# A change to a kernel

A Trainium2 kernel in Tile. Each change is traced through the code before it is run; then its result is given, and at the end why.

## The inputs

From the reference program:

~~~python
D_MODEL = 1024
BATCH = 1
SEQ = 512
DEPTH = 2
DEC_BATCH = 8
DEC_SEQ = 8
PAST_LEN = 4096
PAGE_SIZE = 128
N_RET_HEADS = 8
RET_DK = 64
RET_DV = 128
RET_QK = N_RET_HEADS * RET_DK
RET_V = N_RET_HEADS * RET_DV
RET_CHUNK = 128
ROPE_BASE = 10000.0
CONF_W = 512
CONF_K = 31
SC_W = 512
SC_K = 3
N_BRANCH = 3
D_FF = 2816
IN_COLS = 2 * RET_QK + 2 * RET_V + 2 * CONF_W + 3 * SC_W + N_BRANCH * D_MODEL
N_ADA = 9
kernel_name = "hybrid_retention_conformer_shortconv_step"
_drawn_inputs = setup_inputs
def setup_inputs(seed: int = 0) -> dict:
    key = jax.random.key(seed)
    ks = iter(jax.random.split(key, 64))
    f32 = jnp.float32
    def nrm(shape, scale):
        return jax.random.normal(next(ks), shape, f32) * scale
    def gain(shape):
        return 1.0 + 0.1 * jax.random.normal(next(ks), shape, f32)
    D, L = D_MODEL, DEPTH
    return {
        "x_prompt": nrm((BATCH, SEQ, D), 1.0),
        "x_sample": nrm((DEC_BATCH, DEC_SEQ, D), 1.0),
        "c_prompt": nrm((BATCH, D), 1.0),
        "c_sample": nrm((DEC_BATCH, D), 1.0),
        "state_ret": nrm((L, DEC_BATCH, N_RET_HEADS, RET_DK, RET_DV), 1.0),
        "state_conf": nrm((L, DEC_BATCH, CONF_K - 1, CONF_W), 1.0),
        "state_sconv": nrm((L, DEC_BATCH, SC_K - 1, SC_W), 1.0),
        "w_ada": nrm((L, D, N_ADA * D), 0.5 * D ** -0.5),
        "b_ada": nrm((L, N_ADA * D), 0.01),
        "g_ffn1": gain((L, D)),
        "w1_a": nrm((L, D, D_FF), D ** -0.5),
        "w3_a": nrm((L, D, D_FF), D ** -0.5),
        "w2_a": nrm((L, D_FF, D), D_FF ** -0.5),
        "g_mix": gain((L, D)),
        "w_in": nrm((L, D, IN_COLS), D ** -0.5),
        "b_gate": nrm((L, N_BRANCH * D), 0.01),
        "ret_gn_g": gain((L, RET_V)),
        "w_ret_out": nrm((L, RET_V, D), RET_V ** -0.5),
        "conf_conv_w": nrm((L, CONF_K, CONF_W), CONF_K ** -0.5),
        "conf_conv_b": nrm((L, CONF_W), 0.01),
        "conf_ln_g": gain((L, CONF_W)),
        "conf_ln_b": nrm((L, CONF_W), 0.01),
        "w_conf_out": nrm((L, CONF_W, D), CONF_W ** -0.5),
        "sc_conv_w": nrm((L, SC_K, SC_W), SC_K ** -0.5),
        "w_sc_out": nrm((L, SC_W, D), SC_W ** -0.5),
        "w_o": nrm((L, D, D), D ** -0.5),
        "g_ffn2": gain((L, D)),
        "w1_b": nrm((L, D, D_FF), D ** -0.5),
        "w3_b": nrm((L, D, D_FF), D ** -0.5),
        "w2_b": nrm((L, D_FF, D), D_FF ** -0.5),
        "g_final": gain((D,)),
    }
def setup_inputs(seed=0):
    import zlib
    import numpy as np
    out = dict(_drawn_inputs(seed))
    spreads = {}
    factors = {'b_gate': 8.0,
     'ret_gn_g': 3.646,
     'conf_conv_b': 8.0,
     'conf_ln_g': 3.451,
     'conf_ln_b': 31.484,
     'g_ffn2': 2.883}
    for name, (base, spread) in spreads.items():
        noise = np.random.default_rng([zlib.crc32(name.encode()), seed]).standard_normal(out[name].shape)
        drawn = base * np.exp(spread * noise) if base else spread * noise
        out[name] = __import__('jax').numpy.asarray(drawn.astype(out[name].dtype))
    for name, factor in factors.items():
        out[name] = (out[name] * factor).astype(out[name].dtype)
    return out
~~~

## The kernel

This version passes the check below. Parts that the changes do not touch are left out, as marked.

~~~python
from collections import deque
import numpy as np
import concourse.bass as bass
import concourse.tile as tile
from concourse import mybir
F32 = mybir.dt.float32
F32R = mybir.dt.float32r
I32 = mybir.dt.int32
AF = mybir.ActivationFunctionType
ALU = mybir.AluOpType
PSUM = bass.MemoryType.PSUM
L, D, S, NB, TS = 2, 1024, 512, 8, 8
H, DK, DV = 8, 64, 128
FT = 22
GROUPS = ((0, 6), (6, 8), (14, 8))
HB = 288
NT = 576
NP1 = S - HB
KC = 31
RAW, WB, AHEAD, ADA = 3, 5, 4, 12
POOLK = ((3, 6), (1, 3, 5, 7))
AT = 2
TAPS = 3, 2, 4
SLOTS, TEMPS = 38, 12
V_ADA, V_G1, V_GM, V_G2, V_BG, V_GN, V_CW, V_CB, V_LG, V_LB, V_SW = np.cumsum(
    [0, 72, 8, 8, 8, 24, 8, 124, 4, 4, 4]).tolist()
NV = V_SW + 12
SH1, SC1, GT1, SH2, SC2, GT2, SH3, SC3, GT3 = range(9)
C_MASK, C_SMASK, C_QT, C_KD, C_KDS, C_CD, C_BM, C_BM2, C_ID = np.cumsum(
    [0, 1024, 256, 512, 8, 8, 4, 64, 8]).tolist()
NC = C_ID + 128
T_Q, T_K, T_G, T_CA, T_CB, T_SB, T_SC, T_SX, T_GL = 0, 4, 8, 16, 20, 24, 28, 32, 36
def go(g, n):
    for _ in range(n):
        next(g, None)
def whole(g):
    while True:
        try:
            next(g)
        except StopIteration as e:
            return e.value
class Trunk:
    def __init__(self, nc, tc, d, o, ctx):
        self.nc, self.tc, self.d, self.o = nc, tc, d, o
        pool = lambda name, **k: ctx.enter_context(tc.tile_pool(name=name, **k))
        self.cp = pool("const", bufs=1)
        self.wp = pool("weights", bufs=1)
        self.sp = pool("slots", bufs=SLOTS)
        self.tp = pool("temps", bufs=TEMPS)
        self.pp = pool("psum", bufs=1, space=PSUM)
        self.dp = pool("dram", bufs=1, space=bass.MemoryType.DRAM)
        self.n = 0
        self.steps = []
        self.spare = set()
        self.bg = deque()
        self.rate, self.taps = 1, 3
        self.later = []
        self.hold = True
        self.ada_sb = None
    def name(self, s):
        self.n += 1
        return f"{s}{self.n}"
    def slot(self, shape, dt=F32, what="s"):
        return self.sp.tile(shape, dt, tag="s", name=self.name(what))
    def temp(self, shape, dt=F32, what="t"):
        return self.tp.tile(shape, dt, tag="t", name=self.name(what))
    def lin(self, n=512):
        return self.pp.tile([128, n], F32, tag="lin", bufs=5, name=self.name("pl"))
    def mis(self, n=512):
        return self.pp.tile([128, n], F32, tag="mis", bufs=3, name=self.name("pm"))
    def source(self, key):
        kind, l, *r = key
        a = self.d[kind][l]
        if kind in ("w2a", "w2b"):
            m, g = r
            f, n = GROUPS[g]
            return a[m][:, f * 128:(f + n) * 128], n * 128
        for i in r:
            a = a[i]
        return a, 1024
    def start(self):
        self.keys = [k for ks, _ in self.steps for k in ks]
        self.at = {k: i for i, k in enumerate(self.keys)}
        assert len(self.at) == len(self.keys)
        self.order = np.cumsum([k[0] not in ("ada", "do") for k in self.keys]).tolist()
        self.raw, self.late, self.split = deque(), deque(), {}
        self.n_dma = self.held = self.whole = self.live = self.cur = 0
    def rest(self):
        while self.late:
            lo, t, hi = self.late.popleft()
            self.nc.vector.tensor_sub(lo, t, hi.bitcast(F32))
    def pump(self, later=False):
        nc = self.nc
        while True:
            went = False
            if self.n_dma < len(self.keys) and self.keys[self.n_dma][0] == "do":
                getattr(self, self.keys[self.n_dma][1])()
                self.n_dma += 1
                went = True
            elif self.n_dma < len(self.keys) and self.keys[self.n_dma][0] == "ada":
                if self.whole < ADA and self.n_dma <= self.cur + 2 * ADA:
                    key = self.keys[self.n_dma]
                    self.split[key] = self.slot([128, 512], what="ada")
                    nc.sync.dma_start(self.split[key], self.source(key)[0])
                    self.n_dma += 1
                    self.whole += 1
                    went = True
            elif self.n_dma < len(self.keys) and self.held < RAW:
                src, n = self.source(self.keys[self.n_dma])
                t = self.wp.tile([128, 1024], F32, tag="raw", bufs=RAW, name=self.name("raw"))
                nc.sync.dma_start(t[:, :n], src)
                self.raw.append((self.n_dma, t, n))
                self.n_dma += 1
                self.held += 1
                went = True
            if self.raw and not self.hold and self.order[self.raw[0][0]] <= self.order[self.cur] + AHEAD:
                key = self.keys[self.raw[0][0]]
                spare = key in self.spare
                if spare or self.live < WB:
                    _, t, n = self.raw.popleft()
                    if spare:
                        w = [[self.slot([128, 512], F32R, "w") for _ in range(2)] for _ in range(2)]
                    else:
                        w = [[self.wp.tile([128, 1024], F32R, tag=x, bufs=WB, name=self.name(x))] for x in ("hi", "lo")]
                        self.live += 1
                    for i, (hi, lo) in enumerate(zip(*w)):
                        c = slice(512 * i, 512 * i + (512 if spare else n))
                        m = c.stop - c.start
                        nc.scalar.copy(hi[:, :m], t[:, c])
                        self.late.append((lo[:, :m], t[:, c], hi[:, :m]))
                    if not later:
                        self.rest()
                    self.split[key] = w
                    self.held -= 1
                    went = True
            if not went:
                return
    def use(self, key, later=False):
        self.cur = max(self.cur, self.at[key])
        self.pump(later)
        return self.split[key]
    def free(self, key):
        if key[0] == "ada":
            self.whole -= 1
        elif key not in self.spare:
            self.live -= 1
        del self.split[key]
    def tick(self):
        self.pump()
        self.ada_done()
        later, self.later = self.later, []
        for fn in later:
            fn()
        for _ in range(self.rate):
            if not self.bg:
                return
            try:
                next(self.bg[0])
            except StopIteration:
                self.bg.popleft()
    def drain(self):
        while self.bg:
            try:
                next(self.bg[0])
            except StopIteration:
                self.bg.popleft()
    def three(self, ps, w, kk, x, half, first, last):
        mm = self.nc.tensor.matmul
        i, at = divmod(kk, 8 // len(w[0]))
        hi, lo = w[0][i], w[1][i]
        c = slice(at * 128, (at + 1) * 128)
        t = slice(half * HB, (half + 1) * HB)
        mm(ps[:, :HB], hi[:, c], x[0][:, t], start=first, stop=False)
        mm(ps[:, :HB], hi[:, c], x[1][:, t], start=False, stop=False)
        mm(ps[:, :HB], lo[:, c], x[0][:, t], start=False, stop=last)
    def run(self, w, xs, half, k0=0, at=None, hook=None):
        ps = self.lin(HB)
        for i, x in enumerate(xs):
            self.three(ps, w, k0 + i, x, half, i == 0, i == len(xs) - 1)
            if i == at:
                hook()
        return ps
    def split_act(self, hi, lo, src, bias=None):
        nc = self.nc
        nc.scalar.copy(hi, src)
        nc.vector.tensor_sub(lo, src, hi.bitcast(F32))
    def setup(self):
        nc, cp, d = self.nc, self.cp, self.d
        self.cc = cp.tile([128, C_ID], F32, name="cc")
        self.vec = cp.tile([128, L * NV + 8], F32, name="vec")
        self.ones = cp.tile([128, 128], F32, name="ones")
        self.one512 = cp.tile([128, 128], F32, name="one512")
        self.cs = cp.tile([128, 8, 32], F32, name="cs")
        self.hh = cp.tile([128, 8, NT], F32R, name="hh")
        self.hl = cp.tile([128, 8, NT], F32R, name="hl")
        self.ada = [cp.tile([128, 72, 9], F32, name=f"ada{l}") for l in range(L)]
        self.h = [(self.hh[:, k], self.hl[:, k]) for k in range(8)]
        c = self.temp([128, 72])
        nc.sync.dma_start(c, d["c"])
        nc.gpsimd.memset(self.cs, 0.0)
        nc.gpsimd.memset(self.ones, 1.0)
        nc.gpsimd.memset(self.one512, 1.0 / 512)
        self.x = []
        for k in range(8):
            t = self.slot([128, S], what="x")
            nc.scalar.dma_start(t[:, :HB], d["x"][k][:, :HB])
            self.x.append(t)
        self.xs = self.slot([128, 8, 64], what="xs")
        self.ident = cp.tile([128, 128], F32, name="ident")
        nc.gpsimd.dma_start(self.vec, d["vec"])
        nc.gpsimd.dma_start(self.ident, d["const"][:, C_ID:C_ID + 128])
        nc.scalar.activation(self.cs[:, :, 0:9], c[:].rearrange("p (k n) -> p k n", n=9), AF.Silu)
    def more_x(self):
        self.nc.sync.dma_start(self.xs, self.d["xs"])
        for k in range(8):
            self.nc.sync.dma_start(self.x[k][:, HB:], self.d["x"][k][:, HB:])
    def v(self, l, at, n):
        return self.vec[:, l * NV + at:l * NV + at + n]
    def ada_unit(self, l, b, k):
        nc = self.nc
        if k == 0:
            self.ada_done()
            self.ps_ada = self.mis(256)
        for i in range(2):
            key = ("ada", l, b, k, i)
            w = self.use(key)
            c, r = k // 4, 2 * (k % 4) + i
            for j in range(4):
                nc.tensor.matmul(self.ps_ada[32 * j:32 * j + 32, 128 * c:128 * c + 128], self.cs[:, r],
                                 w[:, 128 * j:128 * j + 128], start=(r == 0), stop=(r == 7))
            self.free(key)
        if k == 7:
            self.ada_sb = l, b, self.temp([128, 256])
            nc.vector.tensor_copy(self.ada_sb[2], self.ps_ada)
    def ada_done(self):
        if not self.ada_sb:
            return
        nc = self.nc
        l, b, sb = self.ada_sb
        self.ada_sb = None
        pt = self.mis(256)
        for j in range(2):
            nc.tensor.transpose(pt[:, j * 128:(j + 1) * 128], sb[:, j * 128:(j + 1) * 128], self.ident)
        pv = pt[:].rearrange("p (h j r) -> p j h r", h=2, j=4)
        for s, k, i, n in (((SH1, 4 * b, 0, 4), (SC1, 4 * b, 4, 4)) if b < 2 else ((b, 0, 0, 8),)):
            at = 8 * s + k
            out = self.ada[l][:, at:at + n, :]
            bias = self.v(l, V_ADA + at, n)
            nc.vector.tensor_add(out.rearrange("p (j h) c -> p j h c", h=2), pv[:, i // 2:(i + n) // 2, :, 0:9],
                                 bias.rearrange("p (j h) -> p j h", h=2)[:, :, :, None]
                                 .broadcast_to([128, n // 2, 2, 9]))
            if s in (SC1, SC2, SC3):
                g = self.v(l, {SC1: V_G1, SC2: V_GM, SC3: V_G2}[s] + k, n)
                nc.vector.scalar_tensor_tensor(out, out, 1.0, g[:, :, None].broadcast_to([128, n, 9]),
                                               ALU.add, ALU.mult)
            elif s in (GT1, GT3):
                nc.vector.tensor_scalar_mul(out, out, 0.5)
    def rsqrt(self, v, n):
        nc = self.nc
        y = self.temp([128, n])
        t = self.temp([128, n])
        p = v.shape[0]
        y, t = y[:p], t[:p]
        nc.vector.tensor_scalar(y.bitcast(I32), v.bitcast(I32), 1, None, ALU.logical_shift_right)
        yield
        nc.vector.tensor_scalar(y.bitcast(I32), y.bitcast(I32), -1, 0x5F3759DF, ALU.mult, ALU.add)
        yield
        for _ in range(3):
            nc.vector.tensor_mul(t, y, y)
            yield
            nc.vector.scalar_tensor_tensor(t, t, -0.5, v, ALU.mult, ALU.mult)
            yield
            nc.vector.scalar_tensor_tensor(y, t, 1.5, y, ALU.add, ALU.mult)
            yield
        return y
    def stats(self, ssq, half, n, eps):
        nc = self.nc
        ps = self.mis(8)
        for j in range(3):
            a = half * HB + 96 * j
            nc.tensor.matmul(ps[:96, j:j + 1], ssq[:, a:a + 96], self.ones[:, 0:1], start=True, stop=True)
        yield
        v = self.temp([128, 3])
        nc.vector.tensor_scalar(v[:96], ps[:96, 0:3], 1.0 / n, eps, ALU.mult, ALU.add)
        yield
        y = yield from self.rsqrt(v[:96], 3)
        dg = self.temp([128, 3, 96])
        nc.vector.tensor_mul(dg[:96], self.ident[:96, None, 0:96].broadcast_to([96, 3, 96]),
                             y[:, :, None].broadcast_to([96, 3, 96]))
        return dg
    def spread(self, dg):
        ps = self.mis(HB)
        for j in range(3):
            self.nc.tensor.matmul(ps[:, 96 * j:96 * j + 96], self.ones[:96, :], dg[:96, j],
                                  start=True, stop=True)
        return ps
    def new_norm(self):
        self.ssq = self.slot([128, NT], what="ssq")
    def square(self, m, half, pool=False):
        nc = self.nc
        out = self.ssq[:, half * HB:(half + 1) * HB]
        to = out if m == 0 else self.temp([128, HB])[:]
        for a, b, x in ((0, HB, self.x[m][:, :HB]),) if half == 0 else (
                (0, NP1, self.x[m][:, HB:]), (NP1, HB, self.xs[:, m])):
            if pool:
                nc.gpsimd.tensor_mul(to[:, a:b], x, x)
            else:
                nc.scalar.activation(to[:, a:b], x, AF.Square)
        add = (nc.gpsimd if pool else nc.vector).tensor_add
        return (lambda: add(out, out, to)) if m else (lambda: None)
    def mods(self, l, sh, ps, half, early=False):
        nc = self.nc
        a = self.ada[l]
        n = HB if half == 0 else NP1
        c = slice(half * HB, half * HB + n)
        def halves(k, t):
            s = a[:, 8 * sh + k, 0:1]
            hi = self.hh[:, k, c]
            nc.scalar.activation(hi, t, AF.Identity, bias=s)
            if k not in POOLK[half]:
                nc.vector.scalar_tensor_tensor(self.hl[:, k, c], t, s, hi.bitcast(F32), ALU.add, ALU.subtract)
            else:
                z = self.temp([128, HB])[:, :n]
                nc.scalar.activation(z, t, AF.Identity, bias=s)
                nc.gpsimd.tensor_sub(self.hl[:, k, c], z, hi.bitcast(F32))
        before = None
        for k in range(8):
            t = self.temp([128, HB])[:, :n]
            g = a[:, 8 * (sh + 1) + k, 0:1]
            nc.vector.scalar_tensor_tensor(t, self.x[k][:, c], g, ps[:, :n], ALU.mult, ALU.mult)
            if before:
                halves(*before)
            before = k, t
            if k == 3 and early:
                halves(*before)
                before = None
            if k < 7:
                yield
        halves(*before)
        yield
    def mod_sample(self, l, sh, ps, k0=0, n=8):
        nc = self.nc
        a = self.ada[l]
        r = self.temp([128, 64])
        nc.scalar.copy(r, ps[:, NP1:HB])
        t = self.slot([128, n, 64])
        nc.gpsimd.tensor_mul(t, self.xs[:, k0:k0 + n], r[:, None, :].broadcast_to([128, n, 64]))
        tv = t[:].rearrange("p k (b t) -> p k b t", b=8)
        bc = lambda s: a[:, 8 * s + k0:8 * s + k0 + n, 1:9][:, :, :, None].broadcast_to([128, n, 8, 8])
        nc.gpsimd.tensor_mul(tv, tv, bc(sh + 1))
        nc.gpsimd.tensor_add(tv, tv, bc(sh))
        def finish():
            hi = self.hh[:, k0:k0 + n, S:]
            nc.scalar.copy(hi, t)
            nc.gpsimd.tensor_sub(self.hl[:, k0:k0 + n, S:], t, hi.bitcast(F32))
        return finish
    def end(self, keys, xs, post, last):
        ws = [self.use(k) for k in keys]
        for k, w in zip(keys, ws):
            post(k, 0, self.run(w, xs, 0))
        st = {}
        def stats():
            st["d"] = whole(self.stats(self.ssq, 0, D, 1e-6))
        def spread():
            st["g"] = last(self.spread(st["d"]))
            go(st["g"], 2)
        for i, (k, w) in enumerate(zip(keys, ws)):
            ps = self.run(w, xs, 1, 0, {0: 4, 1: 6}.get(i), {0: stats, 1: spread}.get(i))
            self.free(k)
            if i == 2:
                go(st["g"], 2)
            elif i == 3:
                go(st["g"], 1)
            add = post(k, 1, ps, False)
            if i == 0:
                self.pump(True)
            elif i < 3:
                go(st["g"], 1)
            add()
            if i == 3:
                go(st["g"], 1)
            self.rest()
    def outer(self, ws, half, hooks={}):
        ps = [self.lin(HB) for _ in ws]
        for k in range(8):
            for w, p in zip(ws, ps):
                self.three(p, w, k, self.h[k], half, k == 0, k == 7)
            if k in hooks:
                hooks[k]()
        return ps
    def begin(self, l, sh, pairs, post):
        st = {}
        def stats():
            st["d"] = whole(self.stats(self.ssq, 1, D, 1e-6))
        def spread():
            pr = self.spread(st["d"])
            st["s"] = self.mod_sample(l, sh, pr)
            st["g"] = self.mods(l, sh, pr, 1)
            go(st["g"], 2)
        more = lambda: go(st["g"], 2)
        ws = [self.use(k, True) for k in pairs[0]]
        ps = self.outer(ws, 0, {3: stats, 4: self.rest, 7: spread})
        more()
        post(pairs[0], 0, ps)
        st["s"]()
        ws = [self.use(k) for k in pairs[1]]
        ps = self.outer(ws, 0, {1: more, 3: more})
        post(pairs[1], 0, ps)
        for pair in pairs:
            ps = self.outer([self.use(k) for k in pair], 1)
            for k in pair:
                self.free(k)
            self.pump()
            post(pair, 1, ps)
    def row(self, dg):
        r = self.temp([128, HB])
        self.nc.scalar.copy(r, self.spread(dg))
        return r
    def first_unit(self, u):
        if u[2] == 0:
            self.new_norm()
            for k in range(8):
                self.square(k, 0)()
        elif u[2] == 7:
            self.adds = [self.square(k, 1) for k in range(8)]
        self.ada_unit(*u)
        if u[2] == 3:
            self.dg = whole(self.stats(self.ssq, 0, D, 1e-6))
        elif u[2] == 5:
            self.r0 = self.row(self.dg)
        elif u[2] == 7:
            for add in self.adds[:4]:
                add()
    def begin_first(self, l, sh, pair, post):
        st = {}
        def stats():
            st["d"] = yield from self.stats(self.ssq, 1, D, 1e-6)
        for add in self.adds[4:]:
            add()
        g0, s1 = self.mods(l, sh, self.r0, 0, True), stats()
        self.hold = False
        ws = [self.use(k, True) for k in pair]
        self.hold = True
        for _ in range(4):
            go(s1, 4)
            go(g0, 1)
        self.rest()
        ps = [[self.lin(HB) for _ in ws] for _ in range(2)]
        def products(half, k0):
            for k in range(k0, k0 + 4):
                for w, p in zip(ws, ps[half]):
                    self.three(p, w, k, self.h[k], half, k == 0, k == 7)
        for k in range(4):
            self.ada_unit(0, 1, k)
        r1 = self.row(st["d"])
        for k in range(4, 8):
            self.ada_unit(0, 1, k)
        finish = self.mod_sample(l, sh, r1, 0, 4)
        g1 = self.mods(l, sh, r1, 1, True)
        go(g1, 4)
        finish()
        products(0, 0)
        self.ada_done()
        self.hold = False
        finish = self.mod_sample(l, sh, r1, 4, 4)
        go(g0, 4)
        products(1, 0)
        go(g1, 4)
        finish()
        for half in range(2):
            products(half, 4)
        for half in range(2):
            post(pair, half, ps[half])
        for k in pair:
            self.free(k)
    def residual(self, l, gate, final):
        def post(key, half, ps, now=True):
            nc = self.nc
            m = key[2]
            a = self.ada[l]
            g = a[:, 8 * gate + m, 0:1]
            if half == 0:
                x = self.x[m][:, :HB]
                nc.vector.scalar_tensor_tensor(x, ps[:, :HB], g, x, ALU.mult, ALU.add)
            else:
                x = self.x[m][:, HB:]
                nc.vector.scalar_tensor_tensor(x, ps[:, :NP1], g, x, ALU.mult, ALU.add)
                t = self.temp([128, 8, 8])
                gs = a[:, 8 * gate + m, 1:9]
                nc.vector.tensor_mul(t, ps[:, NP1:HB].rearrange("p (b t) -> p b t", b=8),
                                     gs[:, :, None].broadcast_to([128, 8, 8]))
                xs = self.xs[:, m]
                nc.gpsimd.tensor_add(xs, xs, t[:].rearrange("p b t -> p (b t)"))
            add = self.square(m, half, not now and m < 7) if final else lambda: None
            if now:
                add()
            return add
        return post
    def ffn(self, l, ab, sh, fill, first, last):
        w1, w3, w2 = "w1" + ab, "w3" + ab, "w2" + ab
        fill = deque(fill)
        g = {}
        def post(pair, half, ps):
            nc = self.nc
            f = pair[0][2]
            if half == 0:
                g[f] = (self.slot([128, NT], F32R, "ghi"), self.slot([128, NT], F32R, "glo"))
            c = slice(half * HB, (half + 1) * HB)
            s = self.temp([128, HB])
            nc.scalar.activation(s, ps[0][:, :HB], AF.Silu)
            nc.vector.tensor_mul(s, s, ps[1][:, :HB])
            self.split_act(g[f][0][:, c], g[f][1][:, c], s[:])
        def add_fill(n):
            for _ in range(min(n, len(fill))):
                u = fill.popleft()
                self.steps.append(([("ada", *u, i) for i in range(2)], lambda u=u: self.ada_unit(*u)))
        pairs = [[(w1, l, f), (w3, l, f)] for f in range(FT)]
        if not first:
            self.spare |= {pairs[0][1], pairs[1][0]}
        def opening():
            if first:
                self.begin_first(l, sh, pairs[0], post)
            else:
                self.begin(l, sh, pairs[:2], post)
        def pair_step(pair):
            ws = [self.use(k) for k in pair]
            for half in range(2):
                ps = []
                for w, k in zip(ws, pair):
                    ps.append(self.run(w, self.h, half))
                    if half == 1:
                        self.free(k)
                    self.tick()
                post(pair, half, ps)
        def down(keys, final):
            f0, n = GROUPS[keys[0][3]]
            xs = [g[f] for f in range(f0, f0 + n)]
            p = self.residual(l, sh + 2, final)
            if len(keys) == 1:
                w = self.use(keys[0])
                for half in range(2):
                    ps = self.run(w, xs, half)
                    if half == 1:
                        self.free(keys[0])
                    p(keys[0], half, ps)
                    self.tick()
            else:
                self.end(keys, xs, p, last)
        nfill = len(fill)
        for gi, (f0, n) in enumerate(GROUPS):
            for f in range(f0, f0 + n):
                if f == 0:
                    ks = [("ada", 0, 1, k, i) for k in range(8) for i in range(2)]
                    ks = [("do", "more_x")] + pairs[0] + ks if first else pairs[0] + pairs[1]
                    self.steps.append((ks, opening))
                elif f > 1 or first:
                    self.steps.append((pairs[f], lambda f=f: pair_step(pairs[f])))
                    add_fill(0 if first and f == 5 else 2)
            final = gi == 2
            if final:
                self.steps.append(([], self.new_norm))
            for m in range(4 if final else 8):
                k = (w2, l, m, gi)
                self.steps.append(([k], lambda k=k, final=final: down([k], final)))
                add_fill(2 if nfill > 60 else 1)
            if final:
                assert not fill
                ks = [(w2, l, m, gi) for m in range(4, 8)]
                self.steps.append((ks, lambda: down(ks, True)))
    def mixer(self, l, last):
        nc, d = self.nc, self.d
        st = self.steps
        win = lambda t: ("win", l, t)
        self.on = {}
        qkv = {}
        def rot(g, which, half, ps):
            nc = self.nc
            if half == 0:
                qkv[g, which, "r"] = (self.slot([128, NT]), self.slot([128, NT]))
            a, b = qkv[g, which, "r"]
            c = slice(half * HB, (half + 1) * HB)
            cos, sin = self.cos[:, c], self.sin[:, c]
            sc = 0.125 if which == "q" else 1.0
            ts = []
            for p, tab in ((0, cos), (1, sin), (0, sin), (1, cos)):
                t = self.temp([128, HB])
                nc.vector.scalar_tensor_tensor(t, ps[p][:, :HB], sc, tab, ALU.mult, ALU.mult)
                ts.append(t)
                if p == 1:
                    if len(ts) == 2:
                        nc.gpsimd.tensor_sub(a[:, c], ts[0], ts[1])
                    else:
                        nc.gpsimd.tensor_add(b[:, c], ts[2], ts[3])
            if half == 1:
                out = [self.slot([128, NT], what=which), self.slot([128, NT], what=which)]
                for p in range(2):
                    for par in range(2):
                        for s in range(2):
                            j = 2 * p + par
                            nc.sync.dma_start(out[p][64 * par + 32 * s:64 * par + 32 * s + 32],
                                              (a, b)[s][32 * j:32 * j + 32])
                qkv[g, which] = out
                del qkv[g, which, "r"]
        def qk_post(pair, half, ps):
            t = pair[0][2]
            rot((t % 4) // 2, "q" if t < 4 else "k", half, ps)
        def qk_keys(g):
            return [[win(T_Q + 2 * g), win(T_Q + 2 * g + 1)], [win(T_K + 2 * g), win(T_K + 2 * g + 1)]]
        def qk0():
            self.taps = TAPS[0]
            self.cos, self.sin = self.slot([128, NT]), self.slot([128, NT])
            nc.sync.dma_start(self.cos, d["cos"])
            nc.sync.dma_start(self.sin, d["sin"])
            self.begin(l, SH2, qk_keys(0), qk_post)
            self.xd = self.dp.tile([8, 128, S], F32, tag="xd", bufs=2, name=self.name("xd"))
            for k in range(8):
                nc.gpsimd.dma_start(self.xd[k], self.x[k])
            self.x = None
        def pair_step(pair, post):
            ws = [self.use(k) for k in pair]
            for half in range(2):
                ps = []
                for w, k in zip(ws, pair):
                    ps.append(self.run(w, self.h, half))
                    if half == 1:
                        self.free(k)
                    self.tick()
                post(pair, half, ps)
        def vstep(g, kp):
            if kp == 0:
                qkv[g, "ps"] = [self.lin() for _ in range(5)]
            key = ("v", l, g, kp)
            w = self.use(key)
            mm = self.nc.tensor.matmul
            for t in range(5):
                a = min(128 * t, NT - 128)
                ps = qkv[g, "ps"][t]
                for kk in range(2):
                    k = 2 * kp + kk
                    wh, wl = (x[0][:, kk * 512:(kk + 1) * 512] for x in w)
                    xh, xl = (x[:, a:a + 128] for x in self.h[k])
                    mm(ps, xh, wh, start=(k == 0), stop=False)
                    mm(ps, xh, wl, start=False, stop=False)
                    mm(ps, xl, wh, start=False, stop=(k == 7))
                if kp == 3:
                    v = self.slot([128, 512], what="v")
                    if t < 4:
                        nc.scalar.copy(v, ps)
                    else:
                        nc.scalar.copy(v[64:], ps[64:])
                        nc.scalar.copy(v[:64], ps[64:])
                    qkv.setdefault((g, "v"), []).append(v)
                if t in (1, 4):
                    self.tick()
            self.free(key)
            if kp == 3:
                self.bg.append(self.retention(l, g, qkv[g, "q"], qkv[g, "k"], qkv[g, "v"]))
                if g == 1:
                    qkv.clear()
                    self.cos = self.sin = None
        st.append((sum(qk_keys(0), []), qk0))
        self.spare |= set(sum(qk_keys(0), [])[1:3])
        for kp in range(4):
            st.append(([("v", l, 0, kp)], lambda kp=kp: vstep(0, kp)))
        for pair in qk_keys(1):
            st.append((pair, lambda pair=pair: pair_step(pair, qk_post)))
        for kp in range(4):
            st.append(([("v", l, 1, kp)], lambda kp=kp: vstep(1, kp)))
        pr = {}
# ... lines 670 to 711 left out
        def branch(which, n, m):
# ... lines 713 to 722 left out
            for half in range(2):
# ... lines 724 to 727 left out
                pb = self.run(wb, xs, half, k0)
                if half == 1 and (which == "r" or m % 2):
                    self.free(kb)
                self.tick()
# ... lines 732 to 747 left out
        def branch_steps(which, n, ms=range(8)):
            for m in ms:
                if which == "r":
                    keys = [("wro", l, m), win(T_GL + 8 * n + m)]
                else:
                    b = {"s": "wso", "c": "wco"}[which]
                    keys = ([(b, l, m // 2)] if m % 2 == 0 else []) + [win(T_GL + 8 * n + m)]
                st.append((keys, lambda m=m: branch(which, n, m)))
            if 7 in ms:
                st.append(([], lambda: pr.pop(which)))
# ... lines 758 to 810 left out
        def norm():
# ... lines 812 to 818 left out
            for half in range(2):
                c = slice(half * HB, (half + 1) * HB)
                ps = self.mis(HB)
                nc.tensor.matmul(ps, self.one512, a[:, c], start=True, stop=True)
                for i in range(4):
                    nc.vector.tensor_sub(cvs[i][:, c], cvs[i][:, c], ps)
# ... lines 825 to 901 left out
        def reload():
            self.x = []
            for k in range(8):
                t = self.slot([128, S], what="x")
                nc.gpsimd.dma_start(t, self.xd[k])
                self.x.append(t)
            self.new_norm()
        st.append(([], reload))
        def wo(keys):
            p = self.residual(l, GT2, True)
            if len(keys) == 1:
                w = self.use(keys[0])
                for half in range(2):
# ... lines 915 to 926 left out
    def finish_retention(self):
        while 0 not in self.on or 1 not in self.on:
            try:
                next(self.bg[0])
            except StopIteration:
                self.bg.popleft()
    def retention(self, l, g, q, k, v):
# ... lines 934 to 938 left out
        def load(j):
            s0[j], s0t[j] = self.slot([128, 512], what="s0"), self.slot([128, 512], what="s0t")
            nc.sync.dma_start(s0[j], d["s0"][l, 4 * g + j])
            nc.sync.dma_start(s0t[j], d["s0t"][l, 4 * g + j])
# ... lines 943 to 955 left out
        mv = self.cp.tile([128, 18, 2], F32, tag="mv", bufs=2, name=self.name("mv"))
        def head_stats(on, n, at):
            for i in range(n):
                b = self.temp([128, 6])
                nc.vector.bn_stats(b, on[:, 128 * i:128 * i + 128])
                nc.vector.bn_aggr(mv[:, at + i], b)
        on = []
        state = None
        for c in range(4):
            t = slice(128 * c, 128 * c + 128)
            ps = []
            for par in range(2):
                pm = self.mis(256)
                for p in range(2):
                    mm(pm[:, 128 * p:128 * p + 128], k[p][rows(par), t], q[p][rows(par), t], start=True, stop=True)
                ps.append(pm)
            pk = self.mis(256)
# ... lines 973 to 983 left out
            for par in range(2):
                pm = self.mis(256)
                for p in range(2):
                    e = slice(128 * p, 128 * p + 128)
                    j = 2 * p + par
                    mm(pm[:, e], sc[:, par, e], v[c][:, 128 * j:128 * j + 128], start=True, stop=(c == 0))
                    if c:
                        mm(pm[:, e], qd[p][rows(par), t], state[rows(par), e], start=False, stop=True)
                po.append(pm)
            pu = self.mis(256)
            for p in range(2):
                for par in range(2):
                    j = 2 * p + par
                    mm(pu[rows(par), 128 * p:128 * p + 128], kd[:, j], v[c][:, 128 * j:128 * j + 128],
                       start=True, stop=True)
            ot = self.slot([128, 512], what="on")
            for par in range(2):
# ... lines 1001 to 1023 left out
        for p in range(2):
            for par in range(2):
                mm(ps[rows(par), 64 * p:64 * p + 64], k[p][rows(par), S:], q[p][rows(par), S:], start=True, stop=True)
        kd = self.temp([128, 4, 64])
        nc.vector.tensor_mul(kd[:64], pk[:64].rearrange("p (h d) -> p h d", h=4),
# ... lines 1029 to 1034 left out
        for j in range(4):
# ... lines 1036 to 1050 left out
            mm(po[rows(par), e], sc[rows(par), 64 * p:64 * p + 64], v[4][rows(par), 128 * j:128 * j + 128],
               start=True, stop=False)
            for kt in range(4):
                mm(po[rows(par), e], qe[:, kt], s0[j][:, 128 * kt:128 * kt + 128], start=False, stop=(kt == 3))
            pn = self.mis()
            mm(pn, v[4][:64, 128 * j:128 * j + 128], ke[:64].rearrange("p b d -> p (b d)"), start=True, stop=True)
            nc.vector.scalar_tensor_tensor(s0t[j], s0t[j], gam(j), pn, ALU.mult, ALU.add)
            nc.gpsimd.dma_start(o["rets"][l, 4 * g + j], s0t[j])
# ... lines 1059 to 1074 left out
        self.on[g] = (on, ons)
    def build(self):
        nc = self.nc
        def last(l, sh):
            return lambda pr: self.mods(l, sh, pr, 0)
        def consts():
            self.nc.gpsimd.dma_start(self.cc, self.d["const"][:, :C_ID])
# ... lines 1082 to 1085 left out
        def final(pr, half=0):
            nc = self.nc
            n = HB if half == 0 else NP1
            c = slice(half * HB, half * HB + n)
            for k in range(8):
                g = self.vec[:, L * NV + k:L * NV + k + 1]
                t = self.slot([128, HB], what="y")
                nc.vector.scalar_tensor_tensor(t[:, :n], self.x[k][:, c], g, pr[:, :n], ALU.mult, ALU.mult)
                if half:
                    nc.vector.scalar_tensor_tensor(t[:, NP1:], self.xs[:, k], g, pr[:, NP1:], ALU.mult, ALU.mult)
                nc.sync.dma_start(self.o["y"][k][:, half * HB:(half + 1) * HB], t)
                yield
        self.ffn(0, "a", SH1, units(0, 2), True, last(0, SH2))
        self.steps.insert(30, ([], consts))
        self.mixer(0, last(0, SH3))
        self.ffn(0, "b", SH3, units(1, 0), False, last(1, SH1))
        self.ffn(1, "a", SH1, [], False, last(1, SH2))
        self.mixer(1, last(1, SH3))
        self.ffn(1, "b", SH3, [], False, final)
        def closing():
            go(final(self.spread(whole(self.stats(self.ssq, 1, D, 1e-6))), 1), 8)
# ... lines 1107 to 1112 left out
def constants():
# ... lines 1114 to 1122 left out
    same = tok[:, None] // 8 == tok[None, :] // 8
# ... lines 1124 to 1137 left out
    pos = np.concatenate([np.arange(S), np.tile(4096 + np.arange(TS), NB)]).astype(np.float32)
    fr = (10000.0 ** (-np.arange(32) / 32)).astype(np.float32)
    ang = (pos[None, :] * fr[:, None]).astype(np.float64)
    cos = np.tile(np.cos(ang), (4, 1)).astype(np.float32)
    sin = np.tile(np.sin(ang), (4, 1)).astype(np.float32)
    return c, cos, sin
def layouts(a):
    C = np.ascontiguousarray
# ... lines 1146 to 1181 left out
OUTS = {
# ... lines 1183 to 1185 left out
def program(shapes):
    from contextlib import ExitStack
    import concourse.bacc as bacc
    nc = bacc.Bacc("TRN2", target_bir_lowering=False, num_devices=1)
    d = {n: nc.dram_tensor(f"in_{n}", list(s), F32, kind="ExternalInput").ap() for n, s in shapes.items()}
    o = {n: nc.dram_tensor(f"out_{n}", list(s), F32, kind="ExternalOutput").ap() for n, s in OUTS.items()}
    with tile.TileContext(nc) as tc, ExitStack() as ctx:
        Trunk(nc, tc, d, o, ctx).build()
    return nc
def kernel(**inputs):
# ... lines 1196 to 1200 left out
    C = np.ascontiguousarray
# ... lines 1202 to 1212 left out
~~~

## The check

Each version is built for the chip and then run in the instruction-level simulator with its race detector on. The run must end, and the outputs must be finite and agree with the reference within bounds. A version can fail by a data race, a semaphore race, a deadlock, NaN or inf, wrong values, a read of memory that it has not written, or a refusal by the build. The simulator fills memory that was never written with NaN and refuses most reads of bytes that still belong to an earlier tile. Tile gives a tile its slot at its first write; tiles of one tag take their slots in the order in which the code first writes them, while other ready work may be reordered; a deadlock over slots is found when the kernel is built.

## Change 1, to the kernel above

~~~diff
--- before.py
+++ after.py
@@ -55,7 +55,7 @@
         self.bg = deque()
         self.rate, self.taps = 1, 3
         self.later = []
-        self.hold = True
+        self.quota = 0
         self.ada_sb = None
     def name(self, s):
         self.n += 1
@@ -113,11 +113,12 @@
                 self.n_dma += 1
                 self.held += 1
                 went = True
-            if self.raw and not self.hold and self.order[self.raw[0][0]] <= self.order[self.cur] + AHEAD:
+            if self.raw and self.quota and self.order[self.raw[0][0]] <= self.order[self.cur] + AHEAD:
                 key = self.keys[self.raw[0][0]]
                 spare = key in self.spare
                 if spare or self.live < WB:
                     _, t, n = self.raw.popleft()
+                    self.quota -= 1
                     if spare:
                         w = [[self.slot([128, 512], F32R, "w") for _ in range(2)] for _ in range(2)]
                     else:
@@ -413,7 +414,7 @@
             self.pump()
             post(pair, 1, ps)
     def row(self, dg):
-        r = self.temp([128, HB])
+        r = self.slot([128, HB])
         self.nc.scalar.copy(r, self.spread(dg))
         return r
     def first_unit(self, u):
@@ -438,9 +439,9 @@
         for add in self.adds[4:]:
             add()
         g0, s1 = self.mods(l, sh, self.r0, 0, True), stats()
-        self.hold = False
+        self.quota = 2
         ws = [self.use(k, True) for k in pair]
-        self.hold = True
+        self.ada_unit(0, 1, 0)
         for _ in range(4):
             go(s1, 4)
             go(g0, 1)
@@ -450,23 +451,26 @@
             for k in range(k0, k0 + 4):
                 for w, p in zip(ws, ps[half]):
                     self.three(p, w, k, self.h[k], half, k == 0, k == 7)
-        for k in range(4):
+        for k in range(1, 5):
             self.ada_unit(0, 1, k)
         r1 = self.row(st["d"])
-        for k in range(4, 8):
+        for k in range(5, 8):
             self.ada_unit(0, 1, k)
         finish = self.mod_sample(l, sh, r1, 0, 4)
+        self.quota = 2
+        self.pump(True)
+        finish()
         g1 = self.mods(l, sh, r1, 1, True)
         go(g1, 4)
-        finish()
+        self.rest()
         products(0, 0)
         self.ada_done()
-        self.hold = False
         finish = self.mod_sample(l, sh, r1, 4, 4)
         go(g0, 4)
         products(1, 0)
+        finish()
         go(g1, 4)
-        finish()
+        self.quota = len(self.keys)
         for half in range(2):
             products(half, 4)
         for half in range(2):
~~~

### Trace

1. The diff, hunk by hunk.
- Hunk 1: `self.hold = True` becomes `self.quota = 0`.
- Hunk 2: the split branch of `pump` tests `self.quota` and lowers it per split; tags "raw" (3 slots), "hi", "lo" (5 each).
- Hunk 3: `row` takes r from tag "s" (38 slots) instead of tag "t" (12).
- Hunk 4: quota 2 before the first `use`; `ada_unit(0, 1, 0)` moves ahead of the stats loop; tag "mis" (3 slots).
- Hunk 5: unit ranges 1..4 and 5..7; quota 2 and `pump(True)`; both `finish()` calls move ahead of `go(g1, 4)`; a new `self.rest()`; quota ends at `len(self.keys)`.

2. Does every `use` find its split? The opening keys are "do", w1(0), w3(0), 16 ada keys, then w1(1), w3(1), ada, w1(2). `order` is 1, 2 for the pair, stays 2 over the ada keys, then 3, 4, 5. With quota 0 raw holds w1(0), w3(0); a third raw load sits behind the ada keys. `use(w1(0), True)` splits w1(0) (quota 1) and w3(0) (quota 0) once its DMA is issued; `use(w3(0))` raises cur, and `n_dma <= self.cur + 2 * ADA` allows 24 keys of reach. The old code needed both splits at the same point. The quota stops a third split and never goes below 0, since the decrement sits behind the test. Ada keys need no quota. From `self.quota = len(self.keys)` on, the count exceeds the splits that remain.

3. Deferred lo halves. `held` falls at the split while `tensor_sub(lo, t, hi)` waits in `late`. `ada_unit(0, 1, 0)` now calls `use` and so `pump` before `self.rest()`; it can request raw tiles for w1(1), w3(1), w1(2). The first takes the free third slot; the others need the slots of w1(0), w3(0), released by the subs in `rest()`. Those subs need the ScalarE copies of hi, which are issued earlier. With `whole` capped at 12 the raw keys are reached only after ada keys are freed, and the ada DMAs of this block precede them on the sync queue. No sub depends on a later sync DMA, so the chain ends.

4. Second quota. `pump(True)` splits w1(1), w3(1): order 3 and 4 against `order[cur] + AHEAD` = 6, live 2 to 4, under WB = 5. New raw loads wait on their subs, issued by the added `self.rest()` after `go(g1, 4)`. `mods` reads x, r1 and ada, all loaded or computed earlier. Both lo tiles are written before `pair_step(pairs[1])` reads them. After the final quota, the first `use` of the next step has live 2 after `free`, and splits with `later=False`.

5. Tag "mis" with the earlier unit. Order of first writes, new code:
- A: `pt` of block 0. `ada_unit(0, 1, 0)` runs `if k == 0: self.ada_done()`; `ada_sb` is set at (0, 0, 7). If it has not already been flushed, it is flushed here.
- B: `ps_ada`, written at k = 0, held until the copy at k = 7.
- C: stats `ps`, read by `tensor_scalar` in the first `go(s1, 4)`.
- D: `spread` for r1, after unit 4, read by `scalar.copy`.
- E: `pt` of block 1.
B is long lived; two slots remain for A, C, D, each with a reader that does not need B. In `ps_ada` units 0..3 write columns 0:128 (r = 0..7), units 4..7 columns 128:256; `start=(r == 0)` at k = 4 comes after group one has stopped. D is a different tile, so its start flags clear another bank.

6. Who writes `ada[0]` before g0 reads it? `mods` at step k reads `a[:, 8 * (sh + 1) + k]` and `a[:, 8 * sh + k]`. Block 0 writes SH1 0..3 and SC1 0..3. In the old code `go(g0, 1)` ran ahead of `ada_unit(0, 1, 0)`, so block 0 must have been flushed by then in lines of `build` that are left out. In the new code the flush precedes `go(g0, 1)` either way, through step 5. Columns 4..7 come from `self.ada_done()` after `products(0, 0)`, still ahead of `mod_sample(l, sh, r1, 4, 4)` and `go(g0, 4)`. The four early steps cover k = 0..3 only (`early`).

7. The stats generator. Yields: 1 after the matmuls, 1 after v, 2 + 9 in `rsqrt`, 13 in all; the 14th `next` writes dg and sets `st["d"]`; 16 are given. All seven adds into `ssq` half 1 are issued before, since `self.adds[4:]` runs first. The order is unchanged.

8. Moved `finish()`. First call: writes `hh[:, 0:4, 512:]`, `hl[:, 0:4, 512:]` from t, a slot written by the three GpSimd operations just issued. g1 writes `hh[:, k, 288:512]`, disjoint columns. `products(1, 0)` reads k = 0..3 columns 288:576, both parts issued earlier. Second call writes k = 4..7 after `products(1, 0)`, which reads only k = 0..3, and before `products(half, 4)`. The reads of t and hi across ScalarE and GpSimd are tile dependencies that Tile orders. Can ScalarE stall in a cycle? `copy(hi, t)` waits on GpSimd, which waits on `copy(r, ps[:, NP1:HB])`, earlier on ScalarE. GpSimd reads r, xs and ada, all SBUF.

9. Tag "s" against 38 slots. `row` asks [128, 288] fp32, 1152 bytes, below the [128, 576] tiles of the tag, so no size grows. Live in the opening: 8 x, xs, ssq = 10; ada at most 12; r0, r1 = 2; two `mod_sample` tiles; two g tiles at `post`. Total 28. r0 is released after `go(g0, 4)`, r1 after the last `go(g1, 4)`. Any call of `row` in the left-out mixer parts cannot be counted; the printed calls are these two. Tag "t" loses two long holders.

10. Tag "lin": four tiles in `ps`, of 5; first writes are half 0 then half 1, as before.

11. Weighing. No step found an unwritten read, a missing split or a slot cycle. The riskiest new access is the lo halves of w1(1), w3(1), left pending by `self.pump(True)` while their raw slots are wanted by new loads; the added `self.rest()` after `go(g1, 4)` closes it. A slot deadlock through an unseen call of `row` is the residual doubt. The forecast is a pass.

Verdict before the run: it passes the check (chance of passing: 85 in 100).

### Result

The version passed the check.

## Why change 1 passed

A near version deadlocked:

~~~text
DeadlockException: Deadlock detected!
Tile raw103_486 (needed by I-487, InstDMACopy from kernel.py::111) is waiting for a slot of tag 'raw' of pool 'weights' (bufs=3); all of that tag's slots are held by raw89_407, raw90_409, raw95_435.
If the tiles on a line above must be live at the same time, raise bufs= for their tag or give some of them another tag.
  line 1202, in kernel: nc = program({n: v.shape for n, v in d.items()})
  line 1196, in program: with tile.TileContext(nc) as tc, ExitStack() as ctx:
~~~

From that version to this one:

~~~diff
--- before.py
+++ after.py
@@ -463,4 +463,5 @@
         g1 = self.mods(l, sh, r1, 1, True)
         go(g1, 4)
+        self.rest()
         products(0, 0)
         self.ada_done()
@@ -470,5 +471,4 @@
         finish()
         go(g1, 4)
-        self.rest()
         self.quota = len(self.keys)
         for half in range(2):
~~~

The tightest place is `self.pump(True)`. `self.held -= 1` runs at the split, while the raw tile's last reader, `tensor_sub(lo, t, hi.bitcast(F32))`, waits in `late`. By the name counter, raw89, raw90 and raw95 are w1(1), w3(1) and w1(2). The pump splits w1(1), queues raw103 (w3(2)) on `nc.sync`, splits w3(1), then queues four ada DMAs into tag "s", and w1(3). raw103 needs a slot that only those subs release.

This version issues `self.rest()` directly after the first `go(g1, 4)`, with no new tag "s" tile in between, so the subs wait on nothing behind raw103. The near version issued it after the second `go(g1, 4)` and deadlocked with raw103 waiting on those three holders.

The message does not name the edge that closes the cycle. It is likely this one. The second `mod_sample` takes a tag "s" tile, and by the check's rule tiles of one tag are first written in code order, so it follows the ada tiles queued behind raw103. `finish()` waits on it, the activations of `go(g1, 4)` follow on ScalarE, and VectorE's `hl` writes need them ahead of the subs. The Trainium skill, "PSUM — Partial Sum Buffer", gives both queues as strict FIFO; that Tile kept the subs in code order behind the `hl` writes is inferred. A chip run is not run.

The trace in hindsight. Steps 4 and 11 decided it, naming the added `self.rest()`; neither says why it must not wait until after the second `go(g1, 4)`.

Step 3 is false in "it can request raw tiles for w1(1), w3(1), w1(2)". With `whole < ADA`, `ada_unit(0, 1, 0)` reaches 13 of the 16 ada keys. w1(1) and w3(1) load in unit 2 and w1(2) in unit 4, all after the first `self.rest()`.

Step 6 rested on left-out lines of `build` for the old flush of block 0. Step 9's doubt about unseen calls of `row` is settled for slots: the build found no deadlock.

To carry over. Where a prefetcher counts a buffer as free before its deferred last reader is issued, find the DMA that then waits for that slot and what queues behind it. Check that the deferred reader is issued before any new tile of a tag that those queued DMAs write.
